# A change to a kernel

A Trainium2 kernel in raw Bass. Each change is traced through the code before it is run; then its result is given, and at the end why.

## The inputs

From the reference program:

~~~python
D_MODEL = 1024
BATCH = 1
SEQ = 128
DEPTH = 2
DEC_BATCH = 1
DEC_SEQ = 128
PAST_LEN = 128
GRID_W = 64
N_LAYERS_A = (DEPTH + 1) // 2
N_LAYERS_B = DEPTH // 2
A_HEADS = 8
A_DQK = 128
A_DV = 256
A_QK = A_HEADS * A_DQK
A_VW = A_HEADS * A_DV
A_IN_COLS = 2 * A_QK + 2 * A_VW + 4 * A_HEADS
A_CONV = 5
A_CHUNK = 64
B_CONV = 31
D_FF = 3584
N_EXPERTS = 8
TOP_K = 2
EPS = 1e-6
POS_THETA = 10000.0
kernel_name = 'hybrid_mlstm_conformer_diffusion_step'
_drawn_inputs = setup_inputs
def setup_inputs(seed: int = 0) -> dict:
    key = jax.random.key(seed)
    ks = jax.random.split(key, 32)
    nrm = lambda k, shape, s: jax.random.normal(k, shape, jnp.float32) * s
    gain = lambda k, shape: 1.0 + nrm(k, shape, 0.02)
    D = D_MODEL
    return {
        'x_prompt': nrm(ks[0], (BATCH, SEQ, D), 1.0),
        'x_sample': nrm(ks[1], (DEC_BATCH, DEC_SEQ, D), 1.0),
        'state_C': nrm(ks[2], (DEC_BATCH, N_LAYERS_A, 2, A_HEADS, A_DQK, A_DV), 0.5),
        'state_n': nrm(ks[3], (DEC_BATCH, N_LAYERS_A, 2, A_HEADS, A_DQK), 0.5),
        'state_m': nrm(ks[4], (DEC_BATCH, N_LAYERS_A, 2, A_HEADS), 1.0),
        'c': nrm(ks[5], (DEC_BATCH, D), 1.0),
        'c_ctx': nrm(ks[6], (D,), 1.0),
        'w_ada': nrm(ks[7], (DEPTH, D, 6 * D), 0.5 * D ** -0.5),
        'b_ada': nrm(ks[8], (DEPTH, 6 * D), 0.02),
        'norm_mix': gain(ks[9], (DEPTH, D)),
        'norm_ffn': gain(ks[10], (DEPTH, D)),
        'a_w_in': nrm(ks[11], (N_LAYERS_A, D, A_IN_COLS), D ** -0.5),
        'a_w_conv': nrm(ks[12], (N_LAYERS_A, A_CONV, 2 * A_QK), A_CONV ** -0.5),
        'a_b_gate': jnp.array([0.0, 3.0, 0.0, 3.0], jnp.float32)[None, :, None]
                    + nrm(ks[13], (N_LAYERS_A, 4, A_HEADS), 0.1),
        'a_gn': gain(ks[14], (N_LAYERS_A, A_VW)),
        'a_w_out': nrm(ks[15], (N_LAYERS_A, A_VW, D), A_VW ** -0.5),
        'b_w_pw1': nrm(ks[16], (N_LAYERS_B, D, 2 * D), D ** -0.5),
        'b_w_dw': nrm(ks[17], (N_LAYERS_B, B_CONV, D), B_CONV ** -0.5),
        'b_b_dw': nrm(ks[18], (N_LAYERS_B, D), 0.02),
        'b_norm': gain(ks[19], (N_LAYERS_B, D)),
        'b_w_pw2': nrm(ks[20], (N_LAYERS_B, D, D), D ** -0.5),
        'ff_w1': nrm(ks[21], (N_LAYERS_A, D, 2 * D_FF), D ** -0.5),
        'ff_w2': nrm(ks[22], (N_LAYERS_A, D_FF, D), D_FF ** -0.5),
        'moe_router': nrm(ks[23], (N_LAYERS_B, D, N_EXPERTS), D ** -0.5),
        'moe_w1': nrm(ks[24], (N_LAYERS_B, N_EXPERTS, D, 2 * D_FF), D ** -0.5),
        'moe_w2': nrm(ks[25], (N_LAYERS_B, N_EXPERTS, D_FF, D), D_FF ** -0.5),
        'norm_out': gain(ks[26], (D,)),
    }
def setup_inputs(seed=0):
    import zlib
    import numpy as np
    out = dict(_drawn_inputs(seed))
    spreads = {}
    factors = {'state_C': 4.525,
     'state_n': 8.0,
     'state_m': 6.698,
     'norm_ffn': 4.118,
     'a_gn': 6.973,
     'b_b_dw': 8.0,
     'b_norm': 6.695,
     'norm_out': 2.791}
    for name, (base, spread) in spreads.items():
        noise = np.random.default_rng([zlib.crc32(name.encode()), seed]).standard_normal(out[name].shape)
        drawn = base * np.exp(spread * noise) if base else spread * noise
        out[name] = __import__('jax').numpy.asarray(drawn.astype(out[name].dtype))
    for name, factor in factors.items():
        out[name] = (out[name] * factor).astype(out[name].dtype)
    return out
~~~

## The kernel

This version passes the check below. Parts that the changes do not touch are left out, as marked.

~~~python
import numpy as np
import concourse.bass as bass
from concourse import mybir
from contextlib import ExitStack
P = 128
D = 1024
KD = D // P
G = 2
T = G * P
HEADS = 8
DV = 256
DVA = DV + 1
# ... lines 13 to 15 left out
EXPERTS = 8
# ... lines 17 to 19 left out
Q_SCALE = float(P) ** -0.5
ROWS = 32 * (DIR - 1) + HEADS
BIG = 1e30
SLOTS = 7
STAGE = 3072
MIX = 2048
ADA_STAGES = 2 * 6 * D // 256
# ... lines 27 to 49 left out
for _q in range(GROUPS):
    EXPERT_ROWS += [("gate", _q, _k, 0) for _k in range(KD)] + [("up", _q, _k, 0) for _k in range(KD)]
    if _q:
        EXPERT_ROWS += [("down", _q - 1, _c, _h) for _c in range(GC) for _h in range(2)]
EXPERT_ROWS += [("down", GROUPS - 1, _c, _h) for _c in range(GC) for _h in range(2)]
# ... lines 55 to 62 stand in the diff
W_BUFS = 4
FF_CUTS = 2 * FC
FRONT = CUT * ROW // P
def behind(row):
    return min(row // CUT + W_BUFS, CUTS)
# ... lines 68 to 80 left out
C_MASK = 2 * P
C_DESC = C_MASK + DIR * P
C_EPS = C_DESC + G * EXPERTS
C_TRI = C_EPS + 1
C_IOTA = C_TRI + P
# ... lines 86 to 92 stand in the diff
    ALU = mybir.AluOpType
    ACT = mybir.ActivationFunctionType
    X = mybir.AxisListType.X
    ctx = ExitStack()
    with ctx:
        def sb(name, *shape):
            return ctx.enter_context(nc.sbuf_tensor(name, list(shape), f32))
        def sem(name):
            return ctx.enter_context(nc.semaphore(name))
        ring = sb("ring", P, SLOTS, STAGE)
        x = sb("x", P, G, D)
        xn = sb("xn", P, G, D)
        hT = sb("hT", P, KD, T)
        gate_b = sb("gate_b", P, G * D)
        so = sb("so", P, 2 * HEADS, T)
# ... lines 108 to 118 left out
        rstd = sb("rstd", P, G)
        lnv = sb("lnv", P, G)
        small = sb("small", P, 16)
        root = sb("root", P, 4, G)
        f32r = mybir.dt.float32r
# ... lines 124 to 129 stand in the diff
            n = int(np.prod(shape))
            a = work[0:rows, at[0]:at[0] + n]
            at[0] += n
            assert at[0] <= WORK
            if len(shape) == 1:
                return a
            names = "abcd"[:len(shape)]
            return a.rearrange(f"p ({' '.join(names)}) -> p {' '.join(names)}",
                               **{k: v for k, v in zip(names, shape)})
        qkT = carve(2 * HEADS, T)
# ... lines 140 to 158 left out
        ca = carve(2, 2, T)
        eq = carve(2, 2, T)
# ... lines 161 to 163 left out
        fe = carve(2, T)
        fd = carve(T)
        pad31 = carve(KD, G, P + B_TAPS - 1)
        cv = carve(KD, T)
        odd = carve(T)
        z = carve(KD, T)
        ez = carve(KD, T)
        sqb = carve(2, T)
        rb = carve(T)
        assert at[0] <= WORK
        at[0] = 0
        work = so[:, :, :].rearrange("p c t -> p (c t)")
        ff_th = carve(2, T)
# ... lines 177 to 195 stand in the diff
        work = hT[:, :, :].rearrange("p k t -> p (k t)")
        gain_out = work[:, 0:D]
        th = carve(ROW)
        sg = carve(ROW)
        hid_tok = carve(ROW)
# ... lines 201 to 209 stand in the diff
        mask = cst[:, C_MASK:C_MASK + DIR * P].rearrange("p (d t) -> p d t", d=DIR)
        desc = cst[:, C_DESC:C_DESC + G * EXPERTS].rearrange("p (g e) -> p g e", g=G)
        eps = cst[:, C_EPS:C_EPS + 1]
        tri = cst[:, C_TRI:C_TRI + P]
        iota = cst[:, C_IOTA:C_IOTA + P]
        htok = xn
        first.close()
        def part(name, *shape):
            return ctx.enter_context(nc.sbuf_tensor(name, list(shape), f32r))
# ... lines 219 to 221 left out
        hid = part("hid", P, 4, ROW)
        hid_hi, hid_lo = hid[:, 0:2, :], hid[:, 2:4, :]
        hT_hi = hg[:, :, :, :].rearrange("p a k t -> p (a k t)").rearrange("p (k t) -> p k t", t=T)
        hT_lo = [hid[:, 2:4, :].rearrange("p a (k t) -> p (a k) t", t=T), part("hT_lo", P, KD // 2, T)[:, :, :]]
# ... lines 226 to 232 stand in the diff
        stage_used = sem("stage_used")
        cond_exp, cond_ready = sem("cond_exp"), sem("cond_ready")
        dve_chain, act_chain = sem("dve_chain"), sem("act_chain")
        x_ready, ss_ready, rstd_ready, hs_squared = sem("x_ready"), sem("ss_ready"), sem("rstd_ready"), sem("hs_squared")
        xn0_ready, xn1_ready, turned = sem("xn0_ready"), sem("xn1_ready"), sem("turned")
        hT0_ready, hT1_ready = sem("hT0_ready"), sem("hT1_ready")
        mod_ready = sem("mod_ready")
        gates_psum, gate_raw, gate_abs, gate_ln = sem("gates_psum"), sem("gate_raw"), sem("gate_abs"), sem("gate_ln")
        gate_M, gate_exps, nat_ready, cols_psum, cols_ready = (sem("gate_M"), sem("gate_exps"), sem("nat_ready"),
                                                               sem("cols_psum"), sem("cols_ready"))
        memsets = sem("memsets")
        proj_out, conv_done, qk_exp, qk_done, so_ready = (sem("proj_out"), sem("conv_done"), sem("qk_exp"),
                                                          sem("qk_done"), sem("so_ready"))
        front, tmp_ready, p_ready, s_ready, kw_ready = (sem("front"), sem("tmp_ready"), sem("p_ready"),
                                                        sem("s_ready"), sem("kw_ready"))
        num_done, qc_used, num_used, hn_ready = sem("num_done"), sem("qc_used"), sem("num_used"), sem("hn_ready")
        c0_in = [sem("c0_in0"), sem("c0_in1")]
        c_stored = [sem("c_stored0"), sem("c_stored1")]
        m_stored, m_ready, y_stored = sem("m_stored"), sem("m_ready"), sem("y_stored")
        hT_back, og_ready = sem("hT_back"), sem("og_ready")
        gateb_psum, gateb_ready = sem("gateb_psum"), sem("gateb_ready")
        u_done, e_done, act_done = sem("u_done"), sem("e_done"), sem("act_done")
        glu_exp, glu_done, cv_ready, sq_ready, ssq_done = (sem("glu_exp"), sem("glu_done"), sem("cv_ready"),
                                                           sem("sq_ready"), sem("ssq_done"))
        rb_ready, z_ready, ez_ready, zs_ready = sem("rb_ready"), sem("z_ready"), sem("ez_ready"), sem("zs_ready")
        route_psum, route_gap, route_exp = sem("route_psum"), sem("route_gap"), sem("route_exp")
# ... lines 259 to 267 stand in the diff
        block = ctx.enter_context(nc.Block())
        def slot(n):
            return n % SLOTS
        def ada_stage(a):
# ... lines 272 to 280 left out
        def _(sp):
            def load(src, base, count, width, first=0):
                def one(n, row, j):
                    sp.wait_ge(stage_used, n - SLOTS + 1)
                    sp.dma_start(ring[:, slot(base + j), 0:width],
                                 src[bass.ds(row, 1), :, :].rearrange("o p n -> (o p) n")
                                 ).then_inc(loaded[slot(base + j)], 16)
                turns = count // SLOTS
                if turns > 1:
                    with sp.Fori(0, turns) as i:
# ... lines 291 to 297 left out
            for n in range(SLOTS):
                if n == 2:
                    sp.dma_start(x[:, :, :], x_in).then_inc(x_in_s, 16)
                    sp.dma_start(gate[:, 1, :], pos).then_inc(pos_in, 16)
                    sp.dma_start(cst[:, :], consts).then_inc(cst_in, 16)
                sp.dma_start(ring[:, n, 0:MIX], mix[n]).then_inc(loaded[n], 16)
# ... lines 304 to 306 left out
            def expert_stage(m, row, j):
                sp.dma_start(ring[:, slot(ST_MOE + j), :], moe[bass.ds(row, 1), :, :].rearrange("o p n -> (o p) n")
                             ).then_inc(loaded[slot(ST_MOE + j)], 16)
# ... lines 310 to 312 left out
            with sp.Fori(1, (EXPERTS - 1) * FC // SLOTS) as i:
# ... lines 314 to 316 left out
            sp.wait_ge(plan_ready, 1)
            items = sp.value_load(plan[0:1, 7:8], min_val=1, max_val=1 + OVER)
            with sp.Fori(0, items) as k:
                e = sp.value_load(plan[0:1, bass.ds(k + 1, 1)], min_val=0, max_val=EXPERTS - 1)
                with sp.Fori(0, FC // SLOTS) as i:
                    for j in range(SLOTS):
                        sp.wait_ge(split_ready, k * CUTS + i * (2 * SLOTS)
                                   + (FF_CUTS + (EXPERTS - 1) * CUTS + 2 * (j - SLOTS + 1)))
# ... lines 325 to 342 stand in the diff
            def link(ins):
                n_chain[0] += 1
                ins.then_inc(act_chain, 1)
                act.wait_ge(act_chain, n_chain[0])
# ... lines 347 to 356 left out
            def norm_turn(q):
                square_sum(q)
                act.activation(xn[:, 0, :], x[:, 0, :], ACT.Copy, scale=rstd[:, 0:1]).then_inc(xn0_ready, 1)
# ... lines 360 to 367 left out
            def gate_copies(q):
                for i in range(4):
# ... lines 370 to 372 left out
                    act.activation(gate[:, i // 2, (i % 2) * 512:(i % 2 + 1) * 512], ps[:, i, :],
                                   ACT.Copy).then_inc(gateb_ready, 1)
# ... lines 375 to 378 left out
            for w in range(2):
                act.activation(rt[:, w, :, :], ps[0:ROWS, MISC, w * T:(w + 1) * T], ACT.Identity,
# ... lines 381 to 393 left out
            for s in range(N_IN):
                b = UB + s % 2
                act.wait_ge(stage_used, ST_IN + s + 1)
                if s < HEADS:
# ... lines 398 to 402 left out
                    act.activation(pad[:, s % 2, 1, :, 2:P + 2], ps[:, b, T:2 * T].rearrange("p (g t) -> p g t", g=G),
                                   ACT.Copy).then_inc(proj_out, 1)
                elif s < 2 * HEADS:
                    act.activation(vaug[:, :, s - HEADS, 0:DV], ps[:, b, :].rearrange("p (g v) -> p g v", g=G),
                                   ACT.Copy).then_inc(proj_out, 1)
# ... lines 408 to 424 left out
            for it in range(ITS):
# ... lines 426 to 429 left out
                if g == 0:
                    if h >= 2:
                        act.wait_ge(c_stored[h % 2], 16 * (h // 2))
                    act.activation(stc[:, h % 2, :, :], ps[:, QB:QB + 2, 0:DVA], ACT.Copy).then_inc(qc_used, 1)
# ... lines 434 to 448 left out
            def ff_high(c, j):
                n = ST_FF + c
                act.wait_ge(loaded[slot(n)], 16 * (n // SLOTS + 1))
# ... lines 452 to 456 left out
                act.activation(w_hi[:, (2 * c + j) % W_BUFS, :], ring[:, slot(n), j * CUT * ROW:(j + 1) * CUT * ROW],
                               ACT.Copy).then_inc(hi_ready, 1)
# ... lines 459 to 464 left out
            for b in range(2):
                ks = slice(4 * b, 4 * b + 4)
                act.wait_ge(hT0_ready, 8 + 4 * b + 4)
                act.wait_ge(hT1_ready, 8 + 4 * b + 4)
                act.activation(hT_hi[:, ks, :], hT[:, ks, :], ACT.Copy).then_inc(hT_hi_ready, 1)
            gate_copies(1)
            for c in range(FC):
                for j in range(2):
                    if c + 1 < FC:
                        ff_high(c + 1, j)
                    if j == 0:
                        act.wait_ge(u_done, c + 1)
                        act.activation(ff_th[:, c % 2, :], ps[:, UB + c % 2, 0:T], ACT.Tanh, scale=0.5
# ... lines 478 to 480 left out
            for s in range(N_PW1):
                act.wait_ge(stage_used, pw1_stage(s) + 1)
                act.activation(fe[:, s % 2, :], ps[:, UB + s % 2, T:2 * T], ACT.Tanh, scale=0.5).then_inc(glu_exp, 1)
# ... lines 484 to 492 left out
            link(act.activation(rb, ps[:, YB, 0:T], ACT.Ln, scale=1.0 / D, bias=eps))
# ... lines 494 to 500 left out
            act.activation(tk[:, 3, :], tk[:, 2, :], ACT.Exp).then_inc(route_exp, 1)
            for b in range(2):
                act.wait_ge(htok_psum, b + 1)
                act.activation(htok[:, 0, b * 512:(b + 1) * 512], ps[:, YB + b, :], ACT.Copy).then_inc(htok_ready0, 1)
            def hg_high(i):
                act.wait_ge(gathered, i + 1)
                act.activation(hg_hi, ps[:, UB:UB + 2, :].rearrange("p b (k t) -> p (b k) t", k=4), ACT.Copy
                               ).then_inc(hg_hi_ready, 1)
            def last_output(i):
# ... lines 510 to 515 stand in the diff
            with act.Fori(0, items) as i:
# ... lines 517 to 526 stand in the diff
                            act.activation(th, ps[:, 2 * (q % 2), :], ACT.Tanh, scale=0.5).then_inc(e_done, 1)
                        if s == behind(TURN_ROW[q]):
                            act.wait_ge(hid_turned, i * GROUPS + (q + 1))
                            act.activation(hid_hi[:, q % 2, :], ps[:, 6, :], ACT.Copy).then_inc(hid_hi_ready, 1)
                    if s == behind(GATHER_ROW):
                        hg_high(i + 1)
                    if s < CUTS:
                        sl = slot(ST_MOE + s // 2)
                        if s % 2 == 0:
                            act.wait_ge(loaded[sl], i * (16 * FC // SLOTS) + 16 * ((ST_MOE + s // 2) // SLOTS + 1))
                        act.wait_ge(stage_used, i * CUTS + (ST_MOE + s - W_BUFS + 1))
                        act.activation(w_hi[:, s % W_BUFS, :], ring[:, sl, s % 2 * CUT * ROW:(s % 2 + 1) * CUT * ROW],
                                       ACT.Copy).then_inc(hi_ready, 1)
            last_output(items)
            act.wait_ge(act_done, items * GROUPS + FC)
            act.dma_start(gain_out, norm_out).then_inc(no_in, 16)
            square_sum(4)
            act.activation(xn[:, 0, :], x[:, 0, :], ACT.Copy, scale=rstd[:, 0:1]).then_inc(xn0_ready, 1)
# ... lines 545 to 553 left out
        def _(dve):
            n_chain = [0]
            def link(ins):
                n_chain[0] = n_chain[0] + 1
                ins.then_inc(dve_chain, 1)
                dve.wait_ge(dve_chain, n_chain[0])
            STT, TT, TS = dve.scalar_tensor_tensor, dve.tensor_tensor, dve.tensor_scalar
            def rsqrt(out, total, n, width, last=None):
                v, y, t = (root[:, i, 0:width] for i in range(3))
                bits = mybir.dt.int32
                link(TS(v, total, 1.0 / n, EPS, ALU.mult, ALU.add))
                link(TS(t.bitcast(bits), v.bitcast(bits), 1, None, ALU.logical_shift_right))
                link(TS(y.bitcast(bits), t.bitcast(bits), -1.0, float(0x5F3759DF), ALU.mult, ALU.add))
                for step in range(3):
                    link(TT(t, y, y, ALU.mult))
                    link(STT(t, t, -0.5, v, ALU.mult, ALU.mult))
                    end = STT(out if step == 2 else y, t, 1.5, y, ALU.add, ALU.mult)
# ... lines 571 to 576 left out
            TT(silu_c[:, :], vec[:, V_COND:V_COND + KD * G], ce[:, :], ALU.mult).then_inc(cond_ready, 1)
            dve.wait_ge(x_in_s, 16)
            dve.wait_ge(pos_in, 16)
            TT(x[:, 1, :], x[:, 1, :], gate[:, 1, :], ALU.add).then_inc(x_ready, 1)
            def modulation(hv):
# ... lines 582 to 594 left out
                else:
                    TT(mod[:, v, ks, :], src, bias, ALU.add).then_inc(mod_ready, 1)
            def square_sum(q):
# ... lines 598 to 600 left out
                rsqrt(rstd[:, :], ss[:, :], D, G).then_inc(rstd_ready, 1)
                dve.wait_ge(rstd_ready, q + 1)
            def norm(q):
                dve.wait_ge(x_ready, q + 1)
                square_sum(q)
                TS(xn[:, 1, :], x[:, 1, :], rstd[:, 1:2], None, ALU.mult).then_inc(xn1_ready, 1)
            def norm_turn(q):
                if q > 0:
                    norm(q)
                for b in range(2):
# ... lines 611 to 613 left out
                    for i in range(4):
                        k = 4 * b + i
                        TS(hT[:, k, P:T], ps[:, YB + 2 + b, i * P:(i + 1) * P], scl[:, q, k, 1:2], mod[:, 3 * q, k, 1:2],
# ... lines 617 to 625 left out
            STT(rt[:, 4, :, :], rt[:, 3, :, :], -1.0, rt[:, 3, :, :], ALU.mult, ALU.min).then_inc(gate_abs, 1)
            dve.wait_ge(gate_ln, 1)
            link(STT(rt[:, 7, :, :], rt[:, 3, :, :], 0.0, rt[:, 6, :, :], ALU.min, ALU.subtract))
# ... lines 629 to 631 left out
            link(TT(row[:, 0:2, :], rt[:, 2, :, :], rt[:, 3, :, :], ALU.subtract))
            link(dve.tensor_tensor_scan(row[:, 6, :], one, row[:, 0, :], 0.0, ALU.mult, ALU.max))
            link(dve.tensor_tensor_scan(row[:, 7, :], one, row[:, 1, :], rc[:, 2:3], ALU.mult, ALU.max))
            link(TS(small[0:ROWS, 0:1], row[:, 6, P - 1:P], -1.0, None, ALU.mult))
            TT(rt[:, 4, :, :], rt[:, 3, :, :], row[:, 6:8, :], ALU.add).then_inc(gate_M, 1)
# ... lines 637 to 641 left out
            def conv_qk(s):
# ... lines 643 to 645 left out
                for t in range(A_TAPS):
                    for j in range(2):
# ... lines 648 to 650 left out
                        ins = (TS(out, src, w, None, ALU.mult) if t == 0 else STT(out, src, w, out, ALU.mult, ALU.add))
                    if t < A_TAPS - 1:
                        link(ins)
                ins.then_inc(conv_done, 1)
            def silu_qk(s):
# ... lines 656 to 661 stand in the diff
                    silu_qk(s - 1)
            silu_qk(HEADS - 1)
            dve.wait_ge(cols_psum, 1)
            gate_cols = ps[:, MISC, 0:6 * ROWS].rearrange("p (q r) -> p q r", q=6)
            dve.tensor_copy(col, gate_cols)
            link(TS(kscale, gate_cols[:, 4:6, :], 0.5, None, ALU.mult))
            TS(kscale[:, 0, :], kscale[:, 0, :], Q_SCALE, None, ALU.mult).then_inc(cols_ready, 1)
            for s in range(2 * HEADS, N_IN):
                i = 2 * (s - 2 * HEADS)
                dve.wait_ge(proj_out, s + 1)
                TS(so[:, i:i + 2, :], so[:, i:i + 2, :], 1.0, 0.5, ALU.add, ALU.mult).then_inc(so_ready, 1)
            def masked(it):
                dve.wait_ge(front, it + 1)
                TT(tmp[:, it % 2, :, :], ps[:, UB + it % 2, P:3 * P].rearrange("p (d t) -> p d t", d=DIR), mask,
                   ALU.add).then_inc(tmp_ready, 1)
            def out_gate(it):
                h, g = it // 2, it % 2
                dve.wait_ge(hT_back, it + 1)
                for c in range(2):
                    f = 2 * h + c
                    o = so[:, f, g * P:(g + 1) * P]
                    ins = STT(o, ps[:, UB + it % 2, c * P:(c + 1) * P], vec[:, V_GN + f:V_GN + f + 1], o,
# ... lines 684 to 688 left out
            for it in range(ITS):
                h, g = it // 2, it % 2
                b = UB + it % 2
# ... lines 692 to 696 left out
                for d in range(DIR):
                    ins = STT(sT[:, it % 2, d, :], pe_[:, it % 2, d, :], 0.25 * Q_SCALE, ps[:, b, 0:P], ALU.mult,
# ... lines 699 to 731 left out
                STT(hs, src[:, 1, 0:DV], small[:, 15:16], h0, ALU.mult, ALU.add).then_inc(num_used, 1)
# ... lines 733 to 736 left out
                TS(hn, hs, small[:, 6:7], None, ALU.mult).then_inc(hn_ready, 1)
# ... lines 738 to 741 left out
            def residual(q, last_stage, scale=1.0):
# ... lines 743 to 748 left out
                TT(x[:, :, :], x[:, :, :], gate, ALU.add).then_inc(x_ready, 1)
            def ff_low(c, j):
                n = 2 * c + j
                dve.wait_ge(hi_ready, n + 1)
                TT(w_lo[:, n % W_BUFS, :], ring[:, slot(ST_FF + c), j * CUT * ROW:(j + 1) * CUT * ROW],
                   w_hi[:, n % W_BUFS, :].bitcast(f32), ALU.subtract).then_inc(split_ready, 1)
# ... lines 755 to 758 left out
            for b in range(2):
                ks = slice(4 * b, 4 * b + 4)
                dve.wait_ge(hT_hi_ready, b + 1)
                TT(hT_lo[b], hT[:, ks, :], hT_hi[:, ks, :].bitcast(f32), ALU.subtract).then_inc(hT_lo_ready, 1)
# ... lines 763 to 777 left out
            for s in range(N_PW1):
# ... lines 779 to 786 left out
                for t in range(B_TAPS):
# ... lines 788 to 791 left out
                    elif t == 1:
                        ins = TS(to, src, w, None, ALU.mult)
                    else:
                        dve.wait_ge(dve_chain, begun + t - 1)
                        ins = STT(to, src, w, to, ALU.mult, ALU.add)
                    ins.then_inc(dve_chain, 1)
                n_chain[0] = begun + B_TAPS
                dve.wait_ge(dve_chain, n_chain[0])
                TT(out, out, even_odd[1], ALU.add).then_inc(cv_ready, 1)
# ... lines 801 to 804 left out
            for k in range(KD + 2):
                if k < KD:
                    STT(z[:, k, :], cv[:, k, :], vec[:, V_BNORM + k:V_BNORM + k + 1], rb, ALU.mult, ALU.mult
                        ).then_inc(z_ready, 1)
                if k >= 2:
                    dve.wait_ge(ez_ready, k - 1)
                    STT(z[:, k - 2, :], ez[:, k - 2, :], 1.0, z[:, k - 2, :], ALU.add, ALU.mult
# ... lines 812 to 814 left out
            def bc(a):
                return a.unsqueeze(2).to_broadcast([P, G, EXPERTS])
            dve.wait_ge(route_psum, 1)
            link(dve.tensor_copy(lg, ps[:, MISC, 0:G * EXPERTS].rearrange("p (g e) -> p g e", g=G)))
            cur = lg
            for j in range(2):
                link(dve.tensor_reduce(tk[:, j, :], cur, X, ALU.max))
                link(TT(key, cur, bc(tk[:, j, :]), ALU.is_equal))
                link(TT(key, key, desc, ALU.mult))
                link(dve.tensor_reduce(tk[:, 4 + j, :], key, X, ALU.max))
                link(TT(oh[:, j, :, :], desc, bc(tk[:, 4 + j, :]), ALU.is_equal))
                if j == 0:
                    link(STT(l2, oh[:, 0, :, :], -3e38, lg, ALU.mult, ALU.add))
                    cur = l2
            TT(sel, oh[:, 0, :, :], oh[:, 1, :, :], ALU.add).then_inc(sel_ready, 1)
            TT(tk[:, 2, :], tk[:, 1, :], tk[:, 0, :], ALU.subtract).then_inc(route_gap, 1)
            for b in range(2):
                dve.wait_ge(htok_psum, b + 3)
                dve.tensor_copy(htok[:, 1, b * 512:(b + 1) * 512], ps[:, YB + 2 + b, :]).then_inc(htok_ready1, 1)
            dve.wait_ge(route_exp, 1)
# ... lines 835 to 877 stand in the diff
            link(TS(plan_f[:, 0:1], rank[:, EXPERTS - 1:EXPERTS], float(EXPERTS), None, ALU.add))
            link(TS(plan_f[:, 7:8], rank[:, EXPERTS - 1:EXPERTS], 1.0, None, ALU.add))
            dve.tensor_copy(plan[0:1, :], plan_f[0:1, :]).then_inc(plan_ready, 1)
            def hg_low(i):
# ... lines 882 to 905 stand in the diff
                            dve.wait_ge(e_done, i * GROUPS + (FC + q + 1))
                            n_chain[0] = i * GROUPS + (start + q)
                            link(STT(sg, th, 1.0, ps[:, b, :], ALU.add, ALU.mult))
                            STT(hid_tok, sg, 0.5, ps[:, b + 1, :], ALU.mult, ALU.mult).then_inc(act_done, 1)
                        if s == behind(TURN_ROW[q]):
                            dve.wait_ge(hid_hi_ready, i * GROUPS + (q + 1))
                            TT(hid_lo[:, q % 2, :], ps[:, 6, :], hid_hi[:, q % 2, :].bitcast(f32), ALU.subtract
                               ).then_inc(hid_ready, 1)
                    if s == behind(GATHER_ROW):
                        hg_low(i + 1)
                    if s < CUTS:
                        dve.wait_ge(hi_ready, i * CUTS + (FF_CUTS + s + 1))
# ... lines 918 to 940 stand in the diff
            no = gain_out
            STT(xn[:, 1, :], x[:, 1, :], rstd[:, 1:2], no, ALU.mult, ALU.mult).then_inc(fin_ready, 1)
            dve.wait_ge(xn0_ready, 5)
            TT(xn[:, 0, :], xn[:, 0, :], no, ALU.mult).then_inc(fin_ready, 1)
        @block.tensor
        def _(pe):
            def arrived(n, j=None):
                j = n if j is None else j
                sl = slot(j)
                turn = n // SLOTS if isinstance(n, int) else None
                assert turn is not None
                pe.wait_ge(loaded[sl], 16 * (turn + 1))
                return ring[:, sl, :]
            def ada(a, n):
# ... lines 955 to 960 left out
                for j in range(2):
                    c = (2 * (a % 2) + j) * P
                    for k in range(KD):
                        ins = pe.matmul(ps[:, MODB + hv % 2, c:c + P], w[:, k * 256 + j * P:k * 256 + (j + 1) * P],
                                        silu_c[:, k * G:(k + 1) * G].unsqueeze(2).to_broadcast([P, G, P // G]), start=(k == 0), stop=(k == KD - 1))
                ins.then_inc(stage_used, 1)
            def norm_turn(q):
                for g in range(G):
                    pe.wait_ge([xn0_ready, xn1_ready][g], q + 1)
                    for b in range(2):
                        for i in range(4):
                            k = 4 * b + i
                            ins = pe.transpose(ps[:, YB + 2 * g + b, i * P:(i + 1) * P], xn[:, g, k * P:(k + 1) * P],
                                               ident)
# ... lines 975 to 1130 left out
            def square_sum(s):
                pe.wait_ge(sq_ready, s + 1)
                pe.matmul(ps[:, YB, 0:T], ones, sqb[:, s % 2, :], start=(s == 0), stop=(s == N_PW1 - 1)
                          ).then_inc(ssq_done, 1)
            for s in range(N_PW1):
# ... lines 1136 to 1138 left out
                for j in range(2):
                    for k in range(KD):
                        ins = pe.matmul(ps[:, UB + s % 2, j * T:(j + 1) * T], w[:, (j * KD + k) * P:(j * KD + k + 1) * P],
# ... lines 1142 to 1154 left out
            for g in range(G):
                for k in range(KD):
                    ins = pe.matmul(ps[:, MISC, g * EXPERTS:(g + 1) * EXPERTS], tokens(hT, k, g), wr[:, k, :],
# ... lines 1158 to 1160 left out
            for g in range(G):
                for b in range(2):
                    for i in range(4):
                        ins = pe.transpose(ps[:, YB + 2 * g + b, i * P:(i + 1) * P], tokens(hT, 4 * b + i, g), ident)
                    ins.then_inc(htok_psum, 1)
            pe.wait_ge(sel_ready, 1)
            for g in range(G):
                pe.matmul(ps[:, MISC, g * EXPERTS:(g + 1) * EXPERTS], tri, sel[:, g, :], start=True, stop=(g == 0))
                if g == 1:
                    pe.matmul(ps[:, MISC, g * EXPERTS:(g + 1) * EXPERTS], ones, sel[:, 0, :], start=False, stop=True)
            for g in range(G):
                ins = pe.matmul(ps[:, MISC, G * EXPERTS:(G + 1) * EXPERTS], ones, sel[:, g, :], start=(g == 0),
# ... lines 1173 to 1196 stand in the diff
            with pe.Fori(0, items) as i:
                pe.wait_ge(hg_ready, i + 1)
                for r, (kind, q, k, half) in enumerate(EXPERT_ROWS):
                    s = r // CUT
# ... lines 1201 to 1203 left out
                    if kind == "down":
                        if (k, half) == (0, 0):
                            pe.wait_ge(hid_ready, i * GROUPS + (q + 1))
                            if q == 0:
                                pe.wait_ge(y_ready, i + 1)
                        c = slice(k * P, (k + 1) * P)
# ... lines 1210 to 1216 left out
                    if r in UP_END:
                        ins.then_inc(u_done, 1)
                    if r in TURN_ROW:
                        t = TURN_ROW.index(r)
                        pe.wait_ge(act_done, i * GROUPS + (FC + t + 1))
# ... lines 1222 to 1242 stand in the diff
    cst = np.zeros((P, C_ALL), np.float32)
    cst[:, C_ID:C_ID + P] = np.eye(P)
    cst[:, C_ONE:C_ONE + P] = 1.0
    j, t = np.arange(P)[:, None], np.arange(P)[None, :]
    cst[:, C_MASK:C_MASK + P] = np.where(j <= t, 0.0, BIG)
# ... lines 1248 to 1255 left out
    quarter = D // 4
    freqs = (np.float32(10000.0) ** (-np.arange(quarter, dtype=np.float32) / quarter)).astype(np.float32)
    ar, ac = r[:, None] * freqs, c[:, None] * freqs
    pos = np.zeros((P, D), np.float32)
    pos[:, :] = np.concatenate([np.sin(ar), np.cos(ar), np.sin(ac), np.cos(ac)], axis=-1)
    return cst, pos
def kernel(**inputs):
    import concourse.bacc as bacc
    from concourse.bass_utils import run_bass_kernel_spmd
    a = {k: np.asarray(v) for k, v in inputs.items()}
    def chunks(v):
        return v.reshape(-1, P).T
    cond = np.stack([a["c_ctx"], a["c"][0]], axis=0).reshape(G, KD, P).transpose(2, 1, 0).reshape(P, KD * G)
    vecs = np.concatenate([chunks(a["b_ada"]), chunks(a["norm_mix"]), chunks(a["norm_ffn"]), chunks(a["a_gn"]),
                           chunks(a["b_b_dw"]), chunks(a["b_norm"]), chunks(a["a_w_conv"]), chunks(a["b_w_dw"]),
                           cond], axis=1)
    consts, pos = _constants()
    rowc = np.zeros((ROWS, 4), np.float32)
    w_gate = np.zeros((P, KD, 2, ROWS), np.float32)
# ... lines 1275 to 1281 left out
    def columns(w, width):
        n = w.shape[1] // width
# ... lines 1284 to 1322 left out
~~~

## The check

Each version is built for the chip and then run in the instruction-level simulator with its race detector on. The run must end, and the outputs must be finite and agree with the reference within bounds. A version can fail by a data race, a semaphore race, a deadlock, NaN or inf, wrong values, a read of memory that it has not written, or a refusal by the build. The simulator fills memory that was never written with NaN and refuses most reads of bytes that still belong to an earlier tile. The race detector takes semaphore waits and drains, with what follows from them, as order. Queue order serves between TensorE's matmuls and transposes, except in the row-tile case below; on another engine it does not order a compute instruction's write after an earlier compute instruction's read, whatever the distance. It also counts as data races, when nothing orders them, two engines on one PSUM bank and 32-partition quadrant, reads included; two matmuls from different row tiles of one tiling mode into one bank and quadrant; and two Pool instructions in which different Q7 cores both read or both write the same 16 partitions, the cores being counted from each operand's start partition. A wait on an engine's compute instruction covers its earlier compute instructions. Most reads of SBUF or PSUM bytes last written under another tensor's name are refused, padding included.

## Change 1, to the kernel above

~~~diff
--- before.py
+++ after.py
@@ -55,8 +55,7 @@
 assert len(EXPERT_ROWS) == FC * PER
 UP_END = [EXPERT_ROWS.index(("up", _q, KD - 1, 0)) for _q in range(GROUPS)]
 TURN_ROW = [UP_END[_q] + (8 if _q < GROUPS - 1 else 5) for _q in range(GROUPS)]
-SCATTER_ROWS = [40, 46, 52, 58]
-BACK_ROW = 66
+STORED_CUT = 20
 GATHER_ROW = 156
 CUT = 3
 CUTS = len(EXPERT_ROWS) // CUT
@@ -86,7 +85,6 @@
 C_ALL = C_IOTA + P
 OVER = (2 * G * P - 1) // (P + 1)
 ITEMS = EXPERTS + OVER
-COLS = ITEMS + 1
 def mlstm_conformer_kernel(nc, vecs, consts, rowc, x_in, pos, w_gate, w_router, mix, ff, moe, c0, norm_out,
                            y_out, c_out, m_out):
     f32 = mybir.dt.float32
@@ -124,6 +122,9 @@
         first = ExitStack()
         plan_f = sb("plan_f", P, 8)
         plan = ctx.enter_context(nc.sbuf_tensor("plan", [1, 8], mybir.dt.int32))
+        dest = ctx.enter_context(nc.sbuf_tensor("dest", [P, 2 * 2 * G], mybir.dt.uint32))
+        xg = nc.dram_tensor("xg", [(ITEMS + 1) * P, D], f32)
+        yg = nc.dram_tensor("yg", [(ITEMS + 1) * P, D], f32)
         work = first.enter_context(nc.sbuf_tensor("work", [P, WORK], f32))
         at = [0]
         def carve(*shape, rows=P):
@@ -177,19 +178,18 @@
         ff_sg = carve(2, T)
         fact = carve(2, T)
         at[0] = 0
-        acc = carve(G, D)
+        xi = carve(D)
         y_sb = carve(D)
-        pick = carve(G, P)
-        pick_w = carve(G, P)
-        back = carve(G, P)
         lg = carve(G, EXPERTS)
         l2 = carve(G, EXPERTS)
         oh = carve(2, G, EXPERTS)
         key = carve(G, EXPERTS)
         tk = carve(9, G)
         sel = carve(G, EXPERTS)
-        item_pos = carve(G, COLS)
-        item_comb = carve(G, COLS)
+        place = carve(G, EXPERTS)
+        spill = carve(G, EXPERTS)
+        chosen = carve(2, G, EXPERTS)
+        at_row = carve(2, G)
         over = carve(4, EXPERTS)
         assert at[0] <= 2 * HEADS * T
         at[0] = 0
@@ -201,9 +201,9 @@
         more = OVER + 1
         hit = carve(more, EXPERTS)
         hit_desc = carve(more, EXPERTS)
-        prod = carve(G, more, EXPERTS)
-        prod_comb = carve(G, more, EXPERTS)
-        has, who, first_slots = carve(more), carve(more), carve(G, more)
+        has, who = carve(more), carve(more)
+        zeros = qkT[:, 0:D // T, :].rearrange("p c t -> p (c t)")
+        picked = ring[:, 0:2, 0:G * D].rearrange("p j (g n) -> p j g n", g=G)
         gate = gate_b[:, 0:G * D].rearrange("p (g d) -> p g d", g=G)
         ident = cst[:, C_ID:C_ID + P]
         ones = cst[:, C_ONE:C_ONE + P]
@@ -226,7 +226,6 @@
         ff_hi, ff_lo = (hid[:, _n, :].rearrange("p (c t) -> p c t", t=T) for _n in range(2))
         ps = ctx.enter_context(nc.psum_tensor("ps", [P, 8, 512], f32))
         MODB, MISC, UB, YB, QB = 0, 1, 2, 4, 6
-        LAST_BANKS = 0, 1, 7, 6
         vec_in, cst_in, x_in_s, pos_in, late_in = sem("vec_in"), sem("cst_in"), sem("x_in_s"), sem("pos_in"), sem("late_in")
         no_in = sem("no_in")
         loaded = [sem(f"loaded{i}") for i in range(SLOTS)]
@@ -259,9 +258,10 @@
         fin_ready = sem("fin_ready")
         sel_ready, pos_psum, plan_ready = sem("sel_ready"), sem("pos_psum"), sem("plan_ready")
         htok_psum, htok_ready0, htok_ready1 = sem("htok_psum"), sem("htok_ready0"), sem("htok_ready1")
-        pick_ready, gathered, picks_used = sem("pick_ready"), sem("gathered"), sem("picks_used")
-        hg_hi_ready, hg_ready, back_ready = sem("hg_hi_ready"), sem("hg_ready"), sem("back_ready")
-        y_ready, scattered, acc_added = sem("y_ready"), sem("scattered"), sem("acc_added")
+        gathered, hg_hi_ready, hg_ready, y_ready = sem("gathered"), sem("hg_hi_ready"), sem("hg_ready"), sem("y_ready")
+        zeros_ready, xg_zeroed, dest_ready, xg_stored = (sem("zeros_ready"), sem("xg_zeroed"), sem("dest_ready"),
+                                                         sem("xg_stored"))
+        xi_in, yg_stored, picked_in = sem("xi_in"), sem("yg_stored"), sem("picked_in")
         hi_ready, split_ready, front_used = sem("hi_ready"), sem("split_ready"), sem("front_used")
         hT_hi_ready, hT_lo_ready = sem("hT_hi_ready"), sem("hT_lo_ready")
         hid_turned, hid_hi_ready, hid_ready = sem("hid_turned"), sem("hid_hi_ready"), sem("hid_ready")
@@ -325,18 +325,44 @@
                         expert_stage(None, e * FC + i * SLOTS + j, j)
         @block.gpsimd
         def _(pool):
+            pool.memset(zeros, 0.0).then_inc(zeros_ready, 1)
             pool.memset(vaug[:, :, :, DV:DVA], 1.0).then_inc(memsets, 1)
             pool.wait_ge(x_ready, 1)
             pool.memset(pad[:, :, :, :, 0:2], 0.0).then_inc(memsets, 1)
             pool.memset(pad[:, :, :, :, P + 2:P + 4], 0.0).then_inc(memsets, 1)
+            pool.wait_ge(zeros_ready, 1)
+            pool.wait_ge(loaded[0], 16)
+            for i in range(ITEMS + 1):
+                pool.dma_start(xg[i * P:(i + 1) * P, :], zeros).then_inc(xg_zeroed, 16)
             for h in range(HEADS):
                 if h >= 2:
                     pool.wait_ge(num_done, 2 * (h - 2) + 2)
                 pool.dma_start(c0b[:, h % 2, :, :], c0[h]).then_inc(c0_in[h % 2], 16)
             pool.wait_ge(x_ready, 3)
             pool.memset(pad31, 0.0).then_inc(memsets, 1)
-            pool.memset(acc, 0.0).then_inc(acc_added, 1)
-            pool.memset(back, 0.0).then_inc(back_ready, 1)
+            pool.wait_ge(xg_zeroed, 16 * (ITEMS + 1))
+            pool.wait_ge(htok_ready0, 2)
+            pool.wait_ge(htok_ready1, 2)
+            pool.wait_ge(dest_ready, 1)
+            for j in range(2):
+                for g in range(G):
+                    n = j * G + g
+                    pool.indirect_dma_start(xg[:, :], bass.IndirectOffsetOnAxis(ap=dest[:, n:n + 1], axis=0),
+                                            htok[:, g, :], None).then_inc(xg_stored, 16)
+            pool.wait_ge(xg_stored, 64)
+            pool.dma_start(xi, xg[0:P, :]).then_inc(xi_in, 16)
+            pool.wait_ge(plan_ready, 1)
+            items = pool.value_load(plan[0:1, 0:1], min_val=EXPERTS, max_val=ITEMS)
+            with pool.Fori(0, items) as i:
+                pool.wait_ge(gathered, i + 1)
+                pool.dma_start(xi, xg[bass.ds((i + 1) * P, P), :]).then_inc(xi_in, 16)
+            pool.wait_ge(yg_stored, items * 16 + 16)
+            for g in range(G):
+                for j in range(2):
+                    n = 2 * G + j * G + g
+                    pool.indirect_dma_start(picked[:, j, g, :], None, yg[:, :],
+                                            bass.IndirectOffsetOnAxis(ap=dest[:, n:n + 1], axis=0)
+                                            ).then_inc(picked_in, 16)
         @block.scalar
         def _(act):
             n_chain = [0]
@@ -510,6 +536,8 @@
                 act.wait_ge(stage_used, i * CUTS + ST_MOE)
                 act.activation(y_sb.rearrange("p (b n) -> p b n", b=2), ps[:, YB:YB + 2, :], ACT.Copy
                                ).then_inc(y_ready, 1)
+                act.wait_ge(y_ready, i + 1)
+                act.dma_start(yg[bass.ds(i * P, P), :], y_sb).then_inc(yg_stored, 16)
             hg_high(0)
             act.wait_ge(plan_ready, 1)
             items = act.value_load(plan[0:1, 0:1], min_val=EXPERTS, max_val=ITEMS)
@@ -517,10 +545,8 @@
                 for s in range(CUTS + 1):
                     if s == W_BUFS:
                         last_output(i)
-                    if s == behind(BACK_ROW):
-                        act.wait_ge(picks_used, i + 1)
-                        act.activation(back, ps[:, 7, 0:T].rearrange("p (g t) -> p g t", g=G), ACT.Copy
-                                       ).then_inc(back_ready, 1)
+                    if s == STORED_CUT:
+                        act.wait_ge(yg_stored, i * 16 + 16)
                     for q in range(GROUPS):
                         if s == behind(UP_END[q]):
                             act.wait_ge(u_done, i * GROUPS + (FC + q + 1))
@@ -656,6 +682,7 @@
                 dve.wait_ge(qk_exp, s + 1)
                 STT(qkT[:, 2 * s:2 * s + 2, :], eq[:, s % 2, :, :], 1.0, ca[:, s % 2, :, :], ALU.add, ALU.mult
                     ).then_inc(qk_done, 1)
+            dve.wait_ge(xg_zeroed, 16 * (ITEMS + 1))
             for s in range(HEADS):
                 conv_qk(s)
                 if s >= 1:
@@ -835,43 +862,28 @@
             link(TS(tk[:, 6, :], tk[:, 3, :], 1.0, None, ALU.add))
             link(dve.reciprocal(tk[:, 7, :], tk[:, 6, :]))
             link(TT(tk[:, 8, :], tk[:, 7, :], tk[:, 3, :], ALU.mult))
-            link(TT(oh[:, 0, :, :], oh[:, 0, :, :], bc(tk[:, 7, :]), ALU.mult))
-            link(TT(oh[:, 1, :, :], oh[:, 1, :, :], bc(tk[:, 8, :]), ALU.mult))
-            own = item_comb[:, :, 0:EXPERTS]
-            link(TT(own, oh[:, 0, :, :], oh[:, 1, :, :], ALU.add))
             dve.wait_ge(pos_psum, 1)
-            slots = item_pos[:, :, 0:EXPERTS]
-            link(TT(key, ps[:, MISC, 0:G * EXPERTS].rearrange("p (g e) -> p g e", g=G), sel, ALU.mult))
-            link(STT(slots, sel, -1.0, key, ALU.add, ALU.add))
-            def make_picks(i):
-                for g in range(G):
-                    p = item_pos[:, g, bass.ds(i, 1)] if not isinstance(i, int) else item_pos[:, g, i:i + 1]
-                    w = item_comb[:, g, bass.ds(i, 1)] if not isinstance(i, int) else item_comb[:, g, i:i + 1]
-                    TS(pick[:, g, :], iota, p, None, ALU.is_equal)
-                    ins = TS(pick_w[:, g, :], iota, p, w, ALU.is_equal, ALU.mult)
-                ins.then_inc(pick_ready, 1)
-            make_picks(0)
             count, is_over, rank, order = (over[:, n, :] for n in range(4))
             link(dve.tensor_copy(count, ps[:, MISC, G * EXPERTS:(G + 1) * EXPERTS]))
             link(TS(is_over, count, float(P), None, ALU.is_gt))
             link(dve.tensor_tensor_scan(rank, cst[:, C_ONE:C_ONE + EXPERTS], is_over, 0.0, ALU.mult, ALU.add))
             link(TT(order, is_over, rank, ALU.mult))
-            over_items = slice(EXPERTS, COLS)
-            def each(a):
-                return a.unsqueeze(1).to_broadcast([P, G] + list(a.shape[1:]))
+            pos = ps[:, MISC, 0:G * EXPERTS].rearrange("p (g e) -> p g e", g=G)
+            link(STT(spill, order.unsqueeze(1).to_broadcast([P, G, EXPERTS]), -2.0, desc, ALU.add, ALU.add))
+            link(STT(spill, pos, float(P), spill, ALU.is_ge, ALU.mult))
+            link(TT(spill, spill, desc, ALU.subtract))
+            link(STT(place, spill, float(P), pos, ALU.mult, ALU.add))
+            link(TT(chosen, oh, place.unsqueeze(1).to_broadcast([P, 2, G, EXPERTS]), ALU.mult))
+            link(dve.tensor_reduce(at_row, chosen, X, ALU.add))
+            for n in range(2):
+                ins = TS(dest[:, n * 2 * G:(n + 1) * 2 * G], at_row.rearrange("p j g -> p (j g)"),
+                         float((EXPERTS + n) * P), None, ALU.add)
+            ins.then_inc(dest_ready, 1)
             link(TT(hit, order.unsqueeze(1).to_broadcast([P, more, EXPERTS]),
                     iota[:, 1:1 + more].unsqueeze(2).to_broadcast([P, more, EXPERTS]), ALU.is_equal))
-            TT(hit_desc, hit, desc[:, 0, :].unsqueeze(1).to_broadcast([P, more, EXPERTS]), ALU.mult)
-            for g in range(G):
-                of_group = [a[:, g, :].unsqueeze(1).to_broadcast([P, more, EXPERTS]) for a in (slots, own)]
-                STT(prod[:, g, :, :], of_group[0], -float(P), hit, ALU.add, ALU.mult)
-                ins = TT(prod_comb[:, g, :, :], of_group[1], hit, ALU.mult)
-            link(ins)
+            link(TT(hit_desc, hit, desc[:, 0, :].unsqueeze(1).to_broadcast([P, more, EXPERTS]), ALU.mult))
             dve.tensor_reduce(has, hit, X, ALU.add)
-            dve.tensor_reduce(who, hit_desc, X, ALU.add)
-            dve.tensor_reduce(first_slots, prod, X, ALU.add)
-            link(dve.tensor_reduce(item_comb[:, :, over_items], prod_comb, X, ALU.add))
-            STT(item_pos[:, :, over_items], first_slots, -1.0, each(has), ALU.add, ALU.add)
+            link(dve.tensor_reduce(who, hit_desc, X, ALU.add))
             STT(plan_f[:, 2:2 + OVER], has[:, 0:OVER], float(EXPERTS), who[:, 0:OVER], ALU.mult, ALU.subtract)
             dve.memset(plan_f[:, 1:2], float(EXPERTS - 1))
             dve.memset(plan_f[:, 5:7], 0.0)
@@ -882,24 +894,12 @@
                 dve.wait_ge(hg_hi_ready, i + 1)
                 TT(hg_lo, ps[:, UB:UB + 2, :].rearrange("p b (k t) -> p (b k) t", k=4),
                    hg_hi.bitcast(f32), ALU.subtract).then_inc(hg_ready, 1)
-            def add_output(i, n):
-                dve.wait_ge(scattered, i * 4 + (n + 1))
-                dve.wait_ge(acc_added, i * 4 + (n + 1))
-                a = acc[:, n // 2, (n % 2) * 512:(n % 2 + 1) * 512]
-                TT(a, ps[:, 7, :], a, ALU.add).then_inc(acc_added, 1)
             hg_low(0)
             dve.wait_ge(plan_ready, 1)
             items = dve.value_load(plan[0:1, 0:1], min_val=EXPERTS, max_val=ITEMS)
             start = n_chain[0]
             with dve.Fori(0, items) as i:
                 for s in range(CUTS + 1):
-                    for n in range(4):
-                        if s == behind(SCATTER_ROWS[n]):
-                            add_output(i, n)
-                    if s == behind(BACK_ROW) + 1:
-                        dve.wait_ge(picks_used, i + 1)
-                        dve.wait_ge(gathered, i + 1)
-                        make_picks(i + 1)
                     for q in range(GROUPS):
                         b = 2 * (q % 2)
                         if s == behind(UP_END[q]):
@@ -918,23 +918,14 @@
                         TT(w_lo[:, s % W_BUFS, :], ring[:, slot(ST_MOE + s // 2), s % 2 * CUT * ROW:(s % 2 + 1) * CUT * ROW],
                            w_hi[:, s % W_BUFS, :].bitcast(f32), ALU.subtract).then_inc(split_ready, 1)
             n_chain[0] = items * GROUPS + start
-            dve.wait_ge(acc_added, items * 4 + 1)
             dve.wait_ge(gateb_ready, 16)
-            link(TT(acc, acc, gate, ALU.mult))
-            link(TT(x[:, :, :], x[:, :, :], acc, ALU.add))
-            for n in range(5):
-                if n < 4:
-                    part_n = n // 2, slice((n % 2) * 512, (n % 2 + 1) * 512)
-                    dve.wait_ge(scattered, items * 4 + (n + 1))
-                    TT(acc[:, part_n[0], part_n[1]], ps[:, LAST_BANKS[n], :], gate[:, part_n[0], part_n[1]], ALU.mult
-                       ).then_inc(dve_chain, 1)
-                if n > 0:
-                    dve.wait_ge(dve_chain, n_chain[0] + n)
-                    ins = TT(x[:, before[0], before[1]], x[:, before[0], before[1]], acc[:, before[0], before[1]],
-                             ALU.add)
-                before = part_n
+            for g in range(G):
+                dve.wait_ge(picked_in, 32 * (g + 1))
+                link(TS(picked[:, 0, g, :], picked[:, 0, g, :], tk[:, 7, g:g + 1], None, ALU.mult))
+                link(STT(picked[:, 1, g, :], picked[:, 1, g, :], tk[:, 8, g:g + 1], picked[:, 0, g, :], ALU.mult, ALU.add))
+                link(TT(picked[:, 0, g, :], picked[:, 1, g, :], gate[:, g, :], ALU.mult))
+                ins = TT(x[:, g, :], x[:, g, :], picked[:, 0, g, :], ALU.add)
             ins.then_inc(x_ready, 1)
-            n_chain[0] = n_chain[0] + 4
             dve.wait_ge(no_in, 16)
             dve.wait_ge(x_ready, 5)
             square_sum(4)
@@ -1173,24 +1164,13 @@
                                 stop=(g == G - 1))
             ins.then_inc(pos_psum, 1)
             def gather(i):
-                pe.wait_ge(pick_ready, i + 1)
+                pe.wait_ge(xi_in, i * 16 + 16)
                 for k in range(KD):
-                    for g in range(G):
-                        ins = pe.matmul(ps[:, UB + k // 4, (k % 4) * P:(k % 4 + 1) * P], htok[:, g, k * P:(k + 1) * P],
-                                        pick[:, g, :], start=(g == 0), stop=(g == G - 1))
+                    ins = pe.transpose(ps[:, UB + k // 4, (k % 4) * P:(k % 4 + 1) * P], xi[:, k * P:(k + 1) * P], ident)
                 ins.then_inc(gathered, 1)
-            def scatter(i, n):
-                if n == 0:
-                    pe.wait_ge(y_ready, i + 1)
-                    pe.wait_ge(back_ready, i + 1)
-                pe.wait_ge(acc_added, i * 4 + (n + 1))
-                pe.matmul(ps[:, 7, :], back[:, n // 2, :], y_sb[:, (n % 2) * 512:(n % 2 + 1) * 512],
-                          start=True, stop=True).then_inc(scattered, 1)
             def product(out, hi, lo, w, start, stop):
                 w = (slice(None), w[0], slice(w[1], w[1] + ROW))
                 return three(out, hi, lo, w_hi[w], w_lo[w], start, stop)
-            pe.wait_ge(htok_ready0, 2)
-            pe.wait_ge(htok_ready1, 2)
             gather(0)
             pe.wait_ge(plan_ready, 1)
             items = pe.value_load(plan[0:1, 0:1], min_val=EXPERTS, max_val=ITEMS)
@@ -1222,21 +1202,8 @@
                         for c in range(GC):
                             ins = pe.transpose(ps[:, 6, c * P:(c + 1) * P], hid_tok[:, c * P:(c + 1) * P], ident)
                         ins.then_inc(hid_turned, 1)
-                    if r in SCATTER_ROWS:
-                        scatter(i, SCATTER_ROWS.index(r))
-                    if r == BACK_ROW:
-                        pe.wait_ge(acc_added, i * 4 + 5)
-                        for g in range(G):
-                            ins = pe.transpose(ps[:, 7, g * P:(g + 1) * P], pick_w[:, g, :], ident)
-                        ins.then_inc(picks_used, 1)
                     if r == GATHER_ROW:
                         gather(i + 1)
-            pe.wait_ge(acc_added, items * 4 + 1)
-            pe.wait_ge(y_ready, items + 1)
-            pe.wait_ge(back_ready, items + 1)
-            for n in range(4):
-                pe.matmul(ps[:, LAST_BANKS[n], :], back[:, n // 2, :], y_sb[:, (n % 2) * 512:(n % 2 + 1) * 512],
-                          start=True, stop=True).then_inc(scattered, 1)
 _INPUTS = ("vecs", "consts", "rowc", "x_in", "pos", "w_gate", "w_router", "mix", "ff", "moe", "c0", "norm_out")
 _OUTPUTS = (("y_out", (P, G, D)), ("c_out", (HEADS, P, DIR, DVA)), ("m_out", (ROWS, 1)))
 def _constants():
~~~

### Trace

1. Diff in order.
 - Constants: `SCATTER_ROWS`, `BACK_ROW`, `COLS` go; `STORED_CUT = 20` comes.
 - New `dest` [128, 8] uint32, DRAM `xg`, `yg` of (ITEMS + 1) * P rows.
 - Carves in `so`: `acc`, picks, `back` go; `xi`, `place`, `spill`, `chosen`, `at_row` come. `prod` carves go. `zeros` views `qkT`, `picked` views ring slots 0 and 1.
 - Semaphores: picks, back, scattered, acc_added go; zeros_ready, xg_zeroed, dest_ready, xg_stored, xi_in, yg_stored, picked_in come.
 - Pool: zero fill of `xg`, four scatters, a load of `xi` per item, four gathers.
 - ACT: store of `y_sb` into `yg`, wait at cut 20.
 - DVE: wait before the qk loop, row arithmetic, new tail over `picked`.
 - PE: `gather` becomes eight transposes; `scatter` goes, with banks 7 and `LAST_BANKS`.

2. Sizes. OVER = 511 // 129 = 3, ITEMS = 11, so each DRAM tensor has 12 * 128 = 1536 rows. The Pool loop reads `xg` from (i + 1) * 128; with i = 10 it ends at 1536. ACT writes `yg` at i * 128, last i = items ≤ 11, also inside. SBUF grows by 32 bytes per partition for `dest`; the rest are views.

3. Are the row numbers right? `who` sums `desc`, and the plan takes 8 - who, so desc = 8 - e. The old `slots` equalled pos for a selected token and was matched against `iota`, so pos is zero-based. For pos < 128, spill = 0 - desc, place = (e - 8) * 128 + pos, and adding 8 * 128 gives e * 128 + pos. For pos = 130 and order = 1, spill = (1 - 2 + desc) - desc = -1, place = -128 + 130 = 2, plus 1024 gives 1026: item 8, slot 2. The `yg` half adds one more item. `last_output(i)` stores item i - 1 at row i * 128, so item e is at (e + 1) * 128. They agree.

4. Shapes. `chosen` is [P, 2, G, 8] against `place.unsqueeze(1)`; the reduce over X gives [P, 2, G]. Column n = j * G + g matches the Pool's index. `oh` is still one-hot, since the scaling by tk was removed and the weights are applied in the tail. Only `pos` is a PSUM input in each STT, which satisfies the Trainium skill's PSUM page (at most one tensor input from PSUM). The two TS writes of `dest` are covered by the increment on the second.

5. `zeros`. Pool memsets 4 * 256 = 1024 columns, waits `zeros_ready`, then issues 12 DMAs, 192 in all. DVE waits `xg_zeroed` 16 * 12 = 192 before the loop that writes `qkT`. Pool waits the same 192 before the scatters, so zero rows land before token rows. Both waits take the full total, so no partial count can pass. The Pool wait `loaded[0]` at 16 names the first load of slot 0, and the next load of that slot comes only after PE used it.

6. Scatter. Pool waits `htok_ready0` 2, `htok_ready1` 2, `dest_ready` 1. The targets of one token are two different experts, and slots within an expert differ, so no row repeats. `xg_stored` is waited at 64 = 4 * 16, again the total. Then `xg[0:P]` is loaded.

7. `xi` traffic. First trip: `xi_in` reaches 16, PE `gather(0)` transposes and increments `gathered` to 1, Pool waits 1 and loads rows 128..255 to reach 32. Middle i = 4: PE waits 5 * 16 + 16 = 96 for `gather(5)`; Pool has issued that load after `gathered` 5. Last: Pool's load i = items - 1 feeds `gather(items)`. One load is in flight at a time. The transpose puts feature p against slot t, the layout of the old product; unfilled slots are zero.

8. PE lost its `htok_ready` waits. Banks 4 to 7 are read by those copies; `xi_in` follows Pool's waits on both semaphores, so PE writing later banks is still ordered. UB is rewritten by `gather(i + 1)` after `hg_ready` i + 1, which follows ACT's and DVE's reads of what `gather(i)` wrote, and after PE's `act_done` waits, which follow their reads of the odd-q products in the same banks. MISC is read by DVE before `plan_ready`, which PE waits on before the expert loop. These close.

9. `y_sb`. Does ACT overwrite it while its DMA reads? `last_output(i)` issues at cut 4, and cut 20 waits i * 16 + 16, before `last_output(i + 1)`. The DMA itself waits `y_ready` i + 1. After the loop the value is items * 16, and the last store makes it items * 16 + 16, which Pool awaits. The i = 0 store puts old bank 4 and 5 contents in rows 0..127 of `yg`, which no index names.

10. `picked` over ring slots 0 and 1. SP loads 7 experts plus plan column 7 = 1 + overs, in total the item count, so no spare stage arrives. The last `yg` store follows `stage_used` of the last cut, which follows the split by DVE of the last slots. The gathers write after all readers. `xn` as `htok` is rewritten at the end, after the scatters have been awaited.

11. `picked_in`. Pool issues, with no wait between them, (g 0, j 0), (g 0, j 1), (g 1, j 0), (g 1, j 1), each adding 16 to one semaphore. DVE runs `dve.wait_ge(picked_in, 32 * (g + 1))`, so 32 for g = 0 and 64 for g = 1. Is 32 proof that the first two landed? The Trainium skill's DMA page says that each engine posts its own +1 as it finishes, that DMAs sharing a semaphore can fill each other's count, and that nothing orders DMAs across the 16 engines. With four in flight, 32 can be made of, for example, 10 + 8 + 8 + 6. No line puts the g = 1 gathers behind DVE's first wait; Pool waits for nothing there. So increments from the g = 1 gathers can meet the g = 0 wait, and DVE's read of `picked[:, 0, 0, :]` may precede its data. The wait of 64 is sound.

12. Rest of the tail. Each link waits on its own instruction; x[:, 0] is finished before the `x_ready` increment on g = 1. `n_chain` continues from items * GROUPS + start, as link adds to it. tk[:, 7] and tk[:, 8] are not rewritten by printed lines.

13. Forecast. The index arithmetic, the zero fill, the item loads and the stores hold. The remaining fault is the wait of 32 on `picked_in` while 64 counts are in flight from four unordered gathers. It is present for every input, and it is a wait that different increments can meet, so a semaphore race should be reported before any dependent data matter. Doubt remains over whether the detector takes gathers from the one Pool queue as ordered.

Verdict before the run: it fails with a semaphore race (chance of passing: 25 in 100).

### Result

The version failed with a semaphore race.

~~~text
SemaphoreRace: DVE (I-4249) waits for semaphore $195 picked_in >= 32, which can be met by Pool (I-613) (incremented it to 16), Pool (I-616) (incremented it to 32) and also by Pool (I-619) (incremented it to 48), Pool (I-622) (incremented it to 64): on hardware the wait may pass after either.
~~~

## Trying a fix

Step 11 found this fault. DVE (I-4249) is the g = 0 wait for 32; Pool I-613 and I-616 are the g = 0 gathers, I-619 and I-622 the g = 1 gathers that can also meet it. Waiting for all 64 before either group needs no further semaphore.

~~~diff
--- before.py
+++ after.py
@@ -921,5 +921,5 @@
             dve.wait_ge(gateb_ready, 16)
             for g in range(G):
-                dve.wait_ge(picked_in, 32 * (g + 1))
+                dve.wait_ge(picked_in, 64)
                 link(TS(picked[:, 0, g, :], picked[:, 0, g, :], tk[:, 7, g:g + 1], None, ALU.mult))
                 link(STT(picked[:, 1, g, :], picked[:, 1, g, :], tk[:, 8, g:g + 1], picked[:, 0, g, :], ALU.mult, ALU.add))
~~~

Four gathers add 16 each, and 64 is their whole total, so no other increment can stand in for one of them. The repeated wait at g = 1 is already met and cannot block. No storage or semaphore is added. The other shared counters are awaited at full totals or with one DMA in flight. The remaining risk is a data fault in the new tail or in the row indices, which the first report may have hidden. Chance of passing: 82 in 100.

The patched version passed the check.

The run confirms that with the wait at 64 neither the reported race nor another fault is left for the check; the patched version was not run on a chip. The patch cures the fault but adds more order than needed: it gives up the overlap of the g = 0 arithmetic with the g = 1 gathers, which a semaphore for each g would keep. The second wait for 64, at g = 1, adds nothing.

## Why change 1 failed

The deciding rule is in the Trainium skill's DMA page, and the message agrees with it: a DMA's 16 counts come singly from engines that finish independently, so later DMAs can fill a wait that is below the total in flight. Before the change the tail took its data from `acc` and PSUM behind `acc_added` and `scattered`, which the compute engines increment, so no DMA counts stood in those waits.

A chip could be harmed too: DVE could scale `picked[:, 0, 0, :]` while part of it is still stale. The same page reports stale reads on trn2 from two DMAs in flight that share a semaphore. This kernel's own harm is not run.

The trace in hindsight. The forecast of a semaphore race was right, and step 11 decided it. Steps 5 to 9 rest partly on left-out lines, such as the readers of `qkT`; the pass of the patched version agrees with them. The result settles the doubt in step 13: the detector does not take gathers from the one Pool queue as ordered in completion.

To carry over. When several DMAs increment one semaphore, check for each wait every increment that it does not count: it must be ordered after the wait, or after the increments that the wait counts. The g = 1 gathers here are ordered after neither, so the count of 32 does not tell which transfers landed.
